# A change to a kernel

A Trainium2 kernel in raw Bass. Each change is traced through the code before it is run; then its result is given, and at the end why.

## The inputs

From the reference program:

~~~python
D_MODEL = 2048
BATCH = 1
SEQ = 256
DEPTH = 1
DN_HEADS = 16
DN_DK = 128
DN_DV = 128
DN_CONV = 4
DN_CHUNK = 64
DN_QK = DN_HEADS * DN_DK
DN_V = DN_HEADS * DN_DV
DA_HEADS = 16
DA_HEAD_DIM = 64
DA_V_DIM = 2 * DA_HEAD_DIM
DA_QK = DA_HEADS * 2 * DA_HEAD_DIM
DA_V = DA_HEADS * DA_V_DIM
Q_BLOCK = 128
D_FF = -(-8 * D_MODEL // (3 * 256)) * 256
DEEPNORM_ALPHA = (2 * DEPTH) ** 0.25
DEEPNORM_BETA = (8 * DEPTH) ** -0.25
LN_EPS = 1e-5
RMS_EPS = 1e-6
IN_SIZES = (DN_QK, DN_QK, DN_V, DN_V, DN_HEADS, DN_HEADS, DA_QK, DA_QK, DA_V, D_MODEL, D_MODEL)
D_IN = sum(IN_SIZES)
kernel_name = 'hybrid_gdn_diffattn_alibi_deepnorm'
_drawn_inputs = setup_inputs
def setup_inputs(seed: int = 0) -> dict:
    key = jax.random.key(seed)
    ks = jax.random.split(key, 16)
    f32 = jnp.float32
    bounds = _partition_bounds()
    def dense(k, shape, fan_in, gain=1.0):
        return jax.random.normal(k, shape, f32) * (gain * fan_in ** -0.5)
    col_scale = np.ones((D_IN,), np.float32)
    col_scale[bounds[2]:bounds[3]] = DEEPNORM_BETA
    col_scale[bounds[8]:bounds[9]] = DEEPNORM_BETA
    x = jax.random.normal(ks[0], (BATCH, SEQ, D_MODEL), f32)
    w_in = dense(ks[1], (DEPTH, D_MODEL, D_IN), D_MODEL) * jnp.asarray(col_scale)
    conv_w = dense(ks[2], (DEPTH, DN_CONV, 2 * DN_QK + DN_V), DN_CONV)
    a_log = jnp.log(jax.random.uniform(ks[3], (DEPTH, DN_HEADS), f32, 1.0, 16.0))
    dt = jnp.exp(jax.random.uniform(ks[4], (DEPTH, DN_HEADS), f32, math.log(1e-3), math.log(1e-1)))
    dt_bias = dt + jnp.log(-jnp.expm1(-dt))
    dn_norm_w = 1.0 + 0.02 * jax.random.normal(ks[5], (DEPTH, DN_DV), f32)
    da_lambda = 0.1 * jax.random.normal(ks[6], (DEPTH, 4, DA_HEAD_DIM), f32)
    da_norm_w = 1.0 + 0.02 * jax.random.normal(ks[7], (DEPTH, DA_V_DIM), f32)
    w_branch_a = dense(ks[8], (DEPTH, DN_V, D_MODEL), DN_V, DEEPNORM_BETA)
    w_branch_b = dense(ks[9], (DEPTH, DA_V, D_MODEL), DA_V, DEEPNORM_BETA)
    w_out = dense(ks[10], (DEPTH, D_MODEL, D_MODEL), D_MODEL, DEEPNORM_BETA)
    ln_g = 1.0 + 0.02 * jax.random.normal(ks[11], (DEPTH, 2, D_MODEL), f32)
    ln_b = 0.02 * jax.random.normal(ks[12], (DEPTH, 2, D_MODEL), f32)
    w_gate = dense(ks[13], (DEPTH, D_MODEL, D_FF), D_MODEL, DEEPNORM_BETA)
    w_up = dense(ks[14], (DEPTH, D_MODEL, D_FF), D_MODEL, DEEPNORM_BETA)
    w_down = dense(ks[15], (DEPTH, D_FF, D_MODEL), D_FF, DEEPNORM_BETA)
    return {'x': x, 'w_in': w_in, 'conv_w': conv_w, 'a_log': a_log, 'dt_bias': dt_bias,
            'dn_norm_w': dn_norm_w, 'da_lambda': da_lambda, 'da_norm_w': da_norm_w,
            'w_branch_a': w_branch_a, 'w_branch_b': w_branch_b, 'w_out': w_out,
            'ln_g': ln_g, 'ln_b': ln_b, 'w_gate': w_gate, 'w_up': w_up, 'w_down': w_down}
def setup_inputs(seed=0):
    import zlib
    import numpy as np
    out = dict(_drawn_inputs(seed))
    spreads = {}
    factors = {'a_log': 3.048, 'dn_norm_w': 8.0, 'da_lambda': 3.354, 'da_norm_w': 8.0}
    for name, (base, spread) in spreads.items():
        noise = np.random.default_rng([zlib.crc32(name.encode()), seed]).standard_normal(out[name].shape)
        drawn = base * np.exp(spread * noise) if base else spread * noise
        out[name] = __import__('jax').numpy.asarray(drawn.astype(out[name].dtype))
    for name, factor in factors.items():
        out[name] = (out[name] * factor).astype(out[name].dtype)
    return out
~~~

## The kernel

This version passes the check below. Parts that the changes do not touch are left out, as marked.

~~~python
import math
from contextlib import ExitStack
import numpy as np
import concourse.bass as bass
from concourse import mybir
F32 = mybir.dt.float32
I32 = mybir.dt.int32
F32R = mybir.dt.float32r
ALU = mybir.AluOpType
ACT = mybir.ActivationFunctionType
X = mybir.AxisListType.X
P = 128
D = 2048
SEQ = 256
TOK = SEQ // P
KC = D // P
HEADS = 16
HB = 4
NB = HEADS // HB
CH = 64
# ... lines 21 to 23 left out
NG = 512
# ... lines 25 to 29 left out
HEAD_SLOTS = [0, 5, 10, 15]
# ... lines 31 to 70 left out
for _n, _w in [("ident", P), ("after", P), ("same", P), ("upto", CH), ("eye", CH), ("incl", CH),
               ("pairs", CH), ("level", LEVELS * CH), ("negdist", 3 * P), ("slopes", HEADS)]:
# ... lines 73 to 86 left out
def build(nc, xT, xrow, weights, w_ab, consts, early, params, lam_in, ln_in, out):
    ctx = ExitStack()
    def sb(name, shape, dt=F32):
        return ctx.enter_context(nc.sbuf_tensor(name, shape, dt))
    def sem(name):
        return ctx.enter_context(nc.semaphore(name))
    with ctx:
        act_x = sb("act_x", [P, 2, KC, SEQ], F32R)
        act_a = sb("act_a", [P, 2, KC, SEQ], F32R)
        dn = ExitStack()
        def tmp(name, shape):
            return dn.enter_context(nc.sbuf_tensor(name, shape, F32))
        cT = tmp("cT", [P, 3, HB, SEQ])
# ... lines 100 to 103 left out
        T = tmp("T", [P, 8, CH])
        Pm = tmp("Pm", [P, 8, CH])
# ... lines 106 to 112 left out
        S = tmp("S", [P, HB, P])
# ... lines 114 to 117 left out
        act_b = sb("act_b", [P, 2, KC, SEQ], F32R)
# ... lines 119 to 131 left out
        sm = sb("sm", [P, 72])
# ... lines 133 to 140 left out
        qT = sb("qT", [P, HB, SEQ])
        kT = sb("kT", [P, HB, SEQ])
        vda = sb("vda", [P, TOK, NG])
        soft = sb("soft", [P, 9 * P])
        pr = soft[:, 0:6 * P].rearrange("p (m n) -> p m n", m=2)
        pT = soft[:, 6 * P:9 * P]
# ... lines 147 to 149 left out
        turned = soft[:, 0:4 * SEQ].rearrange("p (c s) -> p c s", c=4)
# ... lines 151 to 155 left out
        B = [ctx.enter_context(nc.psum_tensor(f"B{i}", [P, NG], F32)) for i in range(4)]
        def c(name):
            a, b = CONST[name]
            return cst[:, a:b]
# ... lines 160 to 163 left out
        B4 = [b[:, :].rearrange("p (h d) -> p h d", h=HB) for b in B]
        B8 = [b[:, :].rearrange("p (h d) -> p h d", h=8) for b in B]
        C8 = [b[:, 0:8 * SB].rearrange("p (h d) -> p h d", h=8) for b in B]
        TT, WT = Pm[:, :, 0:SB], Pm[:, :, SB:CH]
# ... lines 168 to 178 left out
        def conv_in(kind, h):
            if kind:
                return rawT[:, h, :]
            return B[h // 2][:, h % 2 * SEQ:(h % 2 + 1) * SEQ]
        def bc(ap, n):
            return ap.unsqueeze(2).broadcast_to([P, ap.shape[1], n])
        def rep(ap, m):
            return ap.unsqueeze(1).broadcast_to([P, m, ap.shape[1]])
# ... lines 187 to 196 left out
        xres = [b[:, :, :].rearrange("p h s -> p (h s)").rearrange("p (t n) -> p t n", t=TOK) for b in (qT, kT)]
        w_first = flat(AT[:, :, :])[:, 0:NG].rearrange("p (k c) -> p k c", c=2 * HEADS)
        w_ab2 = act_a[:, 0, 0:4, :].rearrange("p a b -> p (a b)").rearrange("p (k c) -> p k c", c=4 * HEADS)
        warm = flat(TTf[:, :, :])
        centre, sums = (flat(QKT[:, :, :])[:, i * P:(i + 1) * P] for i in range(2))
        vtok = flat(kT[:, :, :]).rearrange("p (a q x) -> p a q x", a=4, x=SB)
        turn_v, turn_o, turn_c = (nc.dram_tensor(n, (4, SB, 4, 8 * SB), F32).ap() for n in ("turn_v", "turn_o", "turn_c"))
        moved = flat(qT[:, :, :]).rearrange("p (a q i) -> p a q i", a=4, i=SB)
        rawT = flat(vda[:, :, :]).rearrange("p (h s) -> p h s", h=HB)
        turn_q, turn_w = (nc.dram_tensor(n, (4, SB, 4, 8 * SB), F32).ap() for n in ("turn_q", "turn_w"))
# ... lines 207 to 212 stand in the diff
            return (flat(hraw[:, :, :]) if last_four(jj) else gate_b(1))[:, a * P:b * P]
        def p_rows(jj):
            return p_at(jj, 0, 3)
        def p_spare(jj):
            return p_at(jj, 3, 5)
        def p_land(jj):
            return p_at(jj, 5, 8).rearrange("p (a m i) -> p a m i", a=4, i=SB)
        def o_rows(jj):
            return flat(hraw[:, :, :]) if last_four(jj) else gate_b(0)
        def o_land(jj):
            return landed(qT) if last_four(jj) else gate_b(2).rearrange("p (a q x) -> p a q x", a=4, x=SB)
# ... lines 224 to 226 left out
        xf = [b[:, t, :].rearrange("p (q s) -> p q s", q=4) for b in (hraw, vda) for t in range(TOK)]
# ... lines 228 to 266 left out
        counted = """pe_conv dve_raw dve_conv act_silu dve_cw act_tap
# ... lines 268 to 270 left out
            dve_oh dve_oS pe_oT act_oT dve_oT
            dve_qkT pe_s dve_s1 dve_mx act_exp dve_pd dve_pT pe_pv act_oss dve_oh2 dve_qkS dve_wS
            act_oT2 dve_oT2 dve_m pe_mT dve_turn act_mT dve_mT dve_qs pool_rs dve_ss pool_rinv dve_os pool_os pool_chain conv_chain build_chain scan_chain da_chain gain_chain""".split()
        N = {n: sem(n) for n in once + counted}
# ... lines 275 to 291 left out
        def hi(buf, k, n, t0=0, t1=SEQ):
            return buf[:, 0, bass.ds(k, n), t0:t1]
        def lo(buf, k, n, t0=0, t1=SEQ):
# ... lines 295 to 317 left out
        def _(sp):
# ... lines 319 to 344 left out
            sp.dma_start(vda[:, 0, 0:4 * CH], lam_in).then_inc(const_full, 16)
# ... lines 346 to 352 left out
            for i in range(6):
# ... lines 354 to 356 left out
                if 1 <= i < 5:
                    a = slice((i - 1) * NG, i * NG)
# ... lines 359 to 375 left out
        def _(pe):
            def mm(o, l, r, start=True, stop=True):
                return nc.tensor.matmul(o, l, r, start=start, stop=stop)
            def early_tile(n):
                piece = [i for i, (a, b) in enumerate(XP) if a <= TK * n < b][0]
                for f in range(2):
                    pe.wait_ge((x_hi, x_lo)[f], piece + 1)
                    for k in range(TK):
                        if f == 0:
                            pe.wait_ge(first_hi if n < HALVED and k == 0 else hi_done, n + 1)
                        for t in range(TOK):
                            mm(pg[0][t][:, :], act_x[:, f, TK * n + k, t * P:(t + 1) * P], whi[:, n, k, :],
                               n == f == k == 0, False)
                for k in range(TK):
                    pe.wait_ge(first_lo if n < HALVED and k == 0 else lo_done, n + 1)
                    for t in range(TOK):
                        last = mm(pg[0][t][:, :], act_x[:, 0, TK * n + k, t * P:(t + 1) * P], wlo[:, n, k, :], False, False)
                return last
            def gemm_tile(n, q, a, k0, pair, last):
# ... lines 395 to 400 left out
                for k in range(TK):
                    for t in range(TOK):
# ... lines 403 to 405 left out
                        mm(pg[pair][t][:, :], xh, whi[:, r, k, :], first, False)
                        mm(pg[pair][t][:, :], xh, wlo[:, r, k, :], False, False)
                        end = mm(pg[pair][t][:, :], xl, whi[:, r, k, :], False, last and k == TK - 1)
                end.then_inc(tile_used, 1)
            def half_tile(m, at, x, k0, pair, t, first, last):
                pe.wait_ge(hi_done, m + 1)
                pe.wait_ge(lo_done, m + 1)
                for k in range(TK):
                    xh = x[:, 0, k0 + k, t * P:(t + 1) * P]
                    xl = x[:, 1, k0 + k, t * P:(t + 1) * P]
                    mm(pg[pair][t][:, :], xh, at[0][:, k, :], first and k == 0, False)
                    mm(pg[pair][t][:, :], xh, at[1][:, k, :], False, False)
                    end = mm(pg[pair][t][:, :], xl, at[0][:, k, :], False, last and k == TK - 1)
                return end
            def prologue(s):
                if s in (3, 4):
# ... lines 422 to 424 left out
                    for k in range(8 * (s - 3), 8 * (s - 2)):
# ... lines 426 to 428 left out
                        for f in range(2):
                            last = mm(B[0][0:4 * HEADS, 0:SEQ], w_ab2[:, k, :], act_x[:, f, k, :],
# ... lines 431 to 433 left out
                if s == 5:
# ... lines 435 to 437 left out
                    for t in range(TOK):
                        last = mm(B[1][:, 32 * t:32 * t + 32], oh[0:4 * HEADS, t, :], pz[0:4 * HEADS, 3, :])
                    last.then_inc(N["pe_abT"], 1)
                if s == 8:
                    pe.wait_ge(N["dve_pro"], 1)
                    mm(B[3][:, 0:32], c("same"), g_all[:, :])
                    mm(B[3][:, 32:64], c("after"), g_all[:, :])
                    mm(B[3][:, 64:96], centre, g_all[:, :]).then_inc(N["pe_sc0"], 1)
                if s == 9:
                    pe.wait_ge(N["act_gc"], 1)
                    nc.tensor.transpose(B[3][0:SB, P:2 * P], pz[:, 1, :], ident).then_inc(N["pe_gT"], 1)
# ... lines 449 to 470 left out
            def sub(q):
                return slice(q * SB, (q + 1) * SB)
            def dn_build(j, s):
# ... lines 474 to 481 left out
                if s == 14:
                    pe.wait_ge(N["act_sqk"], 1 + 2 * j + 2)
                    pe.wait_ge(N["dve_ktail"], 1 + j + 1)
                    for t in range(TOK):
                        for h in range(HB):
                            kc = cT[:, 0, h, t * P:(t + 1) * P]
                            last = mm(B4[2 + t][:, h, :], kc, kc)
                    last.then_inc(N["pe_kk"], 1)
                if s in GROW:
                    k = GROW[s]
                    f0, f1 = SB if k == 0 else 0, SB if k == GROWN - 1 else CH
                    pe.wait_ge(N["dve_x"], 1 + GROWN * j + k + 1)
                    waits_end()
                    for i in range(8):
                        for q in range(4):
                            a = sub(q)
                            last = mm(B8[1][a, i, f0:f1], (Tc if k == 0 else Pc)[a, i, :], Pm[a, i, f0:f1])
                    last.then_inc(N["pe_x"], 1)
                if s == OFF_P:
                    pe.wait_ge(N["dve_t"], 1 + 2 * j + 1)
                    waits_end()
                    for i in range(8):
                        for q in (0, 2):
                            last = mm(C8[2][sub(q + 1), i, :], AT[sub(q), i, sub(q + 1)], Tc[sub(q), i, :])
                    last.then_inc(N["pe_p"], 1)
                if s == OFF_T:
                    pe.wait_ge(N["dve_p"], 1 + j + 1)
                    waits_end()
                    for i in range(8):
                        for q in (0, 2):
                            b = sub(q + 1)
                            last = mm(C8[1][sub(q), i, :], Pc[b, i, :], TT[b, i, :])
                    last.then_inc(N["pe_t"], 1)
                if s == OFF_64:
# ... lines 516 to 518 left out
                    for i in range(HB):
                        mm(B8[1][CH:P, i, :], AT[0:CH, i, CH:P], T[0:CH, i, :])
                        last = mm(B8[1][0:CH, HB + i, :], AT[0:CH, HB + i, CH:P], T[0:CH, HB + i, :])
                    last.then_inc(N["pe_p21"], 1)
                if s == OFF_64 + 1:
                    pe.wait_ge(N["act_p21"], 1 + j + 1)
                    waits_end()
                    for i in range(HB):
                        mm(B8[2][0:CH, i, :], Pm[CH:P, i, :], TTf[CH:P, i, CH:P])
                        last = mm(B8[1][0:CH, i, :], Pm[0:CH, HB + i, :], Pm[0:CH, i, :])
                    last.then_inc(N["pe_x21"], 1)
            def dn_scan(j, s, alone=False):
                if s == 0:
                    pe.wait_ge(N["act_silu"], 1 + 3 * j + 3)
                    for t in range(TOK):
                        for h in range(HB):
                            last = mm(B4[3 * t][:, h, :], cT[:, 0, h, t * P:(t + 1) * P], cT[:, 2, h, t * P:(t + 1) * P])
                        last.then_inc(N["pe_kq"], 1)
                s -= SCAN
                if s == 0:
                    pe.wait_ge(N["act_x21"], 1 + j + 1)
                    pe.wait_ge(N["dve_v"], 1 + 2 * j + 1)
                    for h in range(HB):
                        last = mm(B4[1][:, h, :], TTf[:, h, :], vr[:, 0, h, :])
                    last.then_inc(N["pe_z"], 1)
                if s == 1:
                    pe.wait_ge(N["dve_vn"], 1 + 2 * j + 1)
                    pe.wait_ge(N["dve_qk"], 1 + 2 * j + 2)
                    for h in range(HB):
                        last = mm(B4[2][:, h, :], ktail[:, h, :], vn[:, 0, h, :])
                    last.then_inc(N["pe_so"], 1)
                    for h in range(HB):
                        last = mm(B4[3][:, h, :], QKT[:, h, :], vn[:, 0, h, :])
                    last.then_inc(N["pe_so"], 1)
                if s == 2:
                    pe.wait_ge(N["act_s"], 1 + j + 1)
                    for h in range(HB):
                        mm(B4[1][:, h, :], cT[:, 0, h, P:SEQ], S[:, h, :])
                        last = mm(B4[0][:, h, :], cT[:, 2, h, P:SEQ], S[:, h, :])
                    last.then_inc(N["pe_ks"], 1)
                if s == 3:
                    pe.wait_ge(N["dve_r"], 1 + j + 1)
                    for h in range(HB):
                        last = mm(B4[2][:, h, :], TTf[:, HB + h, :], vr[:, 1, h, :])
                    last.then_inc(N["pe_z"], 1)
                if s == 4:
                    pe.wait_ge(N["dve_vn"], 1 + 2 * j + 2)
                    pe.wait_ge(N["act_o0"], 1 + j + 1)
                    for h in range(HB):
                        last = mm(B4[3][:, h, :], QKT[:, HB + h, :], vn[:, 1, h, :])
                    last.then_inc(N["pe_o1"], 1)
                    for t in range(TOK):
                        for h in range(HB):
                            last = nc.tensor.transpose(B4[t][:, h, :], cT[:, 2, h, t * P:(t + 1) * P], ident)
                    last.then_inc(N["pe_qtok"], 1)
                if alone and s in OT_SLOTS:
                    t = OT_SLOTS.index(s)
                    pe.wait_ge(N["dve_oh"], 1 + 2 * j + t + 1)
                    for h in range(HB):
                        last = nc.tensor.transpose(B4[2 + t][:, h, :], od[:, t, h, :], ident)
# ... lines 579 to 605 stand in the diff
                for t in range(TOK):
                    for i in range(4):
                        last = nc.tensor.transpose(B4[t][:, i, :], hraw[:, t, i * P:(i + 1) * P], ident)
                last.then_inc(N["pe_mT"], 1)
            def body(n, g, a, mixes=(), before=None):
                for i in range(4):
                    pair = i % 2
                    pe.wait_ge(evac[pair], g + i // 2)
# ... lines 614 to 621 left out
            for i in range(WARM):
                mm(B[3][:, :], warm[:, 0:P], warm[:, 0:NG])
# ... lines 624 to 712 left out
        def _(act):
# ... lines 714 to 743 left out
            def prologue(s):
# ... lines 745 to 748 left out
                if s == 5:
                    act.wait_ge(N["pe_ab"], 1)
                    copy(oh[0:4 * HEADS, :, :], B[0][0:4 * HEADS, 0:SEQ].rearrange("p (t d) -> p t d", t=TOK)
# ... lines 752 to 755 left out
                    nc.scalar.activation(pz[:, 3, 0:HEADS], par[:, slice(*PARAM["alog"])], ACT.Exp
                                         ).then_inc(N["act_pro"], 1)
                    for t in range(TOK):
                        last = nc.scalar.activation(scal[:, :, 4 * t:4 * t + 4],
                                                    B[1][:, 32 * t:32 * t + HEADS].rearrange("p (j h) -> p j h", h=HB),
# ... lines 761 to 765 left out
                if s == 9:
                    act.wait_ge(N["pe_sc0"], 1)
                    for t in range(TOK):
                        for f, at in (("eg", 0), ("tail", 32)):
                            a0 = SC[f][0] + 4 * t
                            last = nc.scalar.activation(scal[:, :, a0:a0 + 4],
                                                        B[3][:, at + HEADS * t:at + HEADS * t + HEADS]
                                                        .rearrange("p (j h) -> p j h", h=HB), ACT.Exp)
                    last.then_inc(N["act_tot"], 1)
                    for t in range(TOK):
                        by_t = B[3][:, 64 + HEADS * t:64 + HEADS * (t + 1)].rearrange("p (j h) -> p j h", h=HB)
# ... lines 777 to 781 left out
                    copy(sums[0:SB, :], B[3][0:SB, P:2 * P]).then_inc(N["act_gT"], 1)
# ... lines 783 to 817 left out
            def dn_conv(j, s):
                for kind, slots in enumerate(CONV_SLOTS):
# ... lines 820 to 849 left out
            def dn_build(j, s):
# ... lines 851 to 858 left out
                if s == 13:
                    act.wait_ge(N["pe_ktok"], 1 + j + 1)
                    act.wait_ge(N["dve_oh"], 1 + 2 * j)
                    for t in range(TOK):
                        for h in range(HB):
                            i = HB * t + h
                            last = nc.scalar.activation(QKT[:, i, :], B4[3 - 2 * t][:, h, :], ACT.Square,
# ... lines 866 to 871 left out
                if s == OFF_COPY:
                    act.wait_ge(N["dve_t"], 1 + 2 * j + 1)
                    for q in range(4):
                        a = slice(q * SB, (q + 1) * SB)
                        copy(TTf[a, :, a], TT[a])
                    for q in range(2):
                        a = slice(q * SB, (q + 1) * SB)
                        last = copy(T[a, :, a], Tc[a])
                    last.then_inc(N["act_tt"], 1)
                if s == OFF_64:
                    act.wait_ge(N["dve_t"], 1 + 2 * (j + 1))
                    act.wait_ge(N["act_tt"], 1 + j + 1)
                    copy(Pm[0:CH, 0:HB, :], TTf[CH:P, HB:8, CH:P])
                    act.wait_ge(N["pe_p21"], 1 + j + 1)
                    copy(Pm[CH:P, 0:HB, :], B8[1][CH:P, 0:HB, :])
                    copy(Pm[0:CH, HB:8, :], B8[1][0:CH, HB:8, :]).then_inc(N["act_p21"], 1)
                if s == OFF_64 + 1:
                    act.wait_ge(N["pe_x21"], 1 + j + 1)
                    copy(TTf[0:CH, 0:HB, CH:P], B8[2][0:CH, 0:HB, :], -1.0)
                    copy(TTf[0:CH, HB:8, CH:P], B8[1][0:CH, 0:HB, :], -1.0).then_inc(N["act_x21"], 1)
# ... lines 892 to 909 left out
            def dn_scan(j, s, alone=False):
# ... lines 911 to 920 left out
                if s == 5:
                    act.wait_ge(N["dve_o1"], 1 + j + 1)
                    nc.scalar.activation(QKT[:, :, :], od8, ACT.Square).then_inc(N["act_osq"], 1)
                    act.wait_ge(N["pe_qtok"], 1 + j + 1)
                    for t in range(TOK):
                        last = nc.scalar.activation(AT[:, 4 * t:4 * t + 4, :], B4[t], ACT.Square)
# ... lines 927 to 946 left out
            def da_evac(n, i, j, first):
                act.wait_ge(tile_used, n)
                what = ("q", "k", "v", "g")[i] if first else ("g", "q", "k", "v")[i]
                if first and what == "q":
                    act.wait_ge(c_kept, 32 * NB)
                    rows_out(i % 2, lambda t: hraw[:, t, :], scale=CH ** -0.5)
                if first and what == "k":
                    act.wait_ge(N["dve_qkT"], 1 + 1)
                    rows_out(i % 2, lambda t: hraw[:, t, :])
                if not first and what in "qk":
                    which = "qk".index(what)
                    act.wait_ge(N["dve_qkT"], 1 + 2)
# ... lines 959 to 961 left out
                    for t in range(TOK):
                        last = nc.scalar.activation(by_channel[:, t], pg[i % 2][t][:, :].rearrange("p (h b i) -> p h b i", h=HB, b=4),
                                                    ACT.Copy, scale=CH ** -0.5 if what == "q" else 1.0)
# ... lines 965 to 969 left out
                if what == "v":
                    act.wait_ge(N["pe_pv"], 1 + HB * j)
                    rows_out(i % 2, lambda t: vda[:, t, :])
                if what == "g":
                    act.wait_ge(N["dve_oT"], 1 + 2 * NB)
                    rows_out(i % 2, lambda t: gates[:, 0, t, bass.ds(NG * j, NG)])
            def da_mix(j, s):
                for h, s0 in enumerate(HEAD_SLOTS):
                    if s == s0 + 1:
                        act.wait_ge(N["dve_mx"], 1 + HB * j + h + 1)
                        for r, (a, b) in enumerate([(0, P), (P, 3 * P)]):
                            for m in range(2):
                                i = 2 * r + m
                                last = nc.scalar.activation(pr[:, m, a:b], pr[:, m, a:b], ACT.Exp,
                                                            bias=sm[:, 28 + i:29 + i], accum_out=sm[:, 32 + i:33 + i])
                        last.then_inc(N["act_exp"], 1)
                for h, s0 in enumerate(HEAD_SLOTS):
                    if s == PV_SLOTS[h]:
# ... lines 988 to 994 stand in the diff
                for b in range(4):
                    act.dma_start(dst[b * SB:(b + 1) * SB], scratch[:, :, b].rearrange("a x (q i) -> x a q i", i=SB)
                                  ).then_inc(full, 16)
            def qk_back(j, s):
                if s in DA_BACK:
                    which = DA_BACK.index(s)
                    act.wait_ge(q_kept, 16 * (2 * j + which - 1))
                    if which or not isinstance(j, int):
                        act.wait_ge(N["dve_qkS"], 2 * j + which - 1)
# ... lines 1004 to 1009 left out
            def oa_read(b):
                act.wait_ge(w_kept, 16 * (b + 1))
                if isinstance(b, int) and b == NB - 1:
                    act.wait_ge(N["pe_s"], 1 + HEADS)
# ... lines 1014 to 1034 left out
            def gb_evac(n, i):
                act.wait_ge(tile_used, n)
                if i == 0:
                    act.wait_ge(w_kept, 16 * (NB - 1))
                    act.wait_ge(N["dve_qkS"], 1 + 2 * (NB - 1))
# ... lines 1040 to 1076 left out
            def normalize(i, t, cq):
                act.wait_ge(N["act_var"], TOK * i + t + 1)
                yv = y[:, t, cq * NG:(cq + 1) * NG]
                nc.scalar.activation(yv, yv, ACT.Identity, bias=sm[:, 60 + t:61 + t], scale=sm[:, 58 + t:59 + t]
# ... lines 1081 to 1134 left out
            def up(n, g, cnt, place, cq=None):
                first = isinstance(n, int) and n == N_FFN
                for s in range(TPG - 1 if first else 0, 2 * TPG):
# ... lines 1138 to 1141 left out
                    if s == TPG - 1:
# ... lines 1143 to 1146 left out
                        for t in range(TOK):
                            last = nc.scalar.activation(vda[:, t, :], pg[0][t][:, :], ACT.Silu)
                        last.then_inc(evac[0], 1)
            def down(piece, n, g, tiles, buf, cnt, place):
                for s in range(4 * tiles):
# ... lines 1152 to 1159 left out
                    if piece == 2 and s == 3 * tiles:
                        nc.scalar.activation(sm[:, 66:67], sm[:, 56:57], ACT.Sqrt)
            ffn_walk(act, up, down)
            for t in range(TOK):
                act.wait_ge(N["dve_var"], t + 1)
                nc.scalar.activation(sm[:, 58 + t:59 + t], sm[:, 56 + t:57 + t], ACT.Sqrt).then_inc(N["act_root"], 1)
        @block.gpsimd
        def _(pool):
# ... lines 1168 to 1207 left out
            def os_root(i):
                pool.wait_ge(N["dve_os"], 1 + i + 1)
                root(sm[:, 48:50], sm[:, 42:44]).then_inc(N["pool_os"], 1)
# ... lines 1211 to 1224 left out
        def _(dve):
            V = nc.vector
            def tt(o, a, b, op):
                return V.tensor_tensor(o, a, b, op)
# ... lines 1229 to 1232 left out
            def stt(o, a, s, b, op0, op1):
                return V.scalar_tensor_tensor(out=o, in0=a, scalar=s, in1=b, op0=op0, op1=op1)
# ... lines 1235 to 1268 left out
            def prologue(s):
# ... lines 1270 to 1288 left out
                if s == 4:
# ... lines 1290 to 1296 left out
                    V.tensor_reduce(lam[:, :], vda[:, 1, 0:2 * CH].rearrange("p (a d) -> p a d", a=2), X, ALU.add
                                    ).then_inc(N["dve_lam"], 1)
                if s == 5:
                    dve.wait_ge(const_full, 48)
                    dve.wait_ge(N["pe_abT"], 1)
                    for t in range(TOK):
                        pro(tt(pz[:, 0, t * HEADS:(t + 1) * HEADS], B[1][:, 32 * t + HEADS:32 * t + 2 * HEADS], par[:, slice(*PARAM["dt"])],
                               ALU.add))
                    stt(pz[:, 1, :], pz[:, 0, :], -1.0, pz[:, 0, :], ALU.mult, ALU.max).then_inc(N["dve_sc0"], 1)
# ... lines 1306 to 1312 left out
                    for k in range(7, 0, -1):
                        pro(stt(e, e, 2.0 / (2 * k + 1), r2, ALU.add, ALU.mult))
                    pro(stt(e, e, 2.0, r, ALU.add, ALU.mult))
                    pro(stt(e, pz[:, 0, :], 0.0, e, ALU.max, ALU.add))
                    for t in range(TOK):
                        a = slice(t * HEADS, (t + 1) * HEADS)
                        pro(stt(g_all[:, a], e[:, a], -1.0, pz[:, 3, 0:HEADS], ALU.mult, ALU.mult))
                    dve.wait_ge(N["act_lam"], 1)
                    ts(lam[:, 0:1], lam[:, 0:1], lam[:, 1:2], ALU.subtract, LAMBDA_INIT, ALU.add).then_inc(N["dve_pro"], 1)
                if s == 6:
                    dve.wait_ge(N["act_beta"], 1)
                    beta = scal[:, :, slice(*SC["beta"])]
# ... lines 1325 to 1331 left out
            def g_next(j):
                dve.wait_ge(N["act_decay"], 1 + j)
                V.tensor_copy(gcur[:, :].unsqueeze(1), scal[:, bass.ds(j, 1), NCUR:NCUR + 8]).then_inc(N["dve_g"], 1)
            def dn_conv(j, s):
                if s == 4:
                    dve.wait_ge(N["act_tap"], 1 + 6 * j)
                    a0 = PARAM["conv"][0]
                    V.tensor_copy(cw[:, :, :, :].rearrange("p k h c -> p (k h c)").unsqueeze(1),
# ... lines 1340 to 1346 left out
                for kind, slots in enumerate(CONV_SLOTS):
# ... lines 1348 to 1352 left out
                    for back in range(1, CONV):
                        for i in range(2):
                            h = 2 * half + i
                            w = cw[:, kind, h, CONV - 1 - back:CONV - back]
                            dst = cT[:, kind, h, back:SEQ]
                            ins = stt(dst, conv_in(kind, h)[:, 0:SEQ - back], w, dst, ALU.mult, ALU.add)
# ... lines 1359 to 1362 left out
            def v_scaled(j, t):
                tt(vr[:, t].rearrange("p h (a x) -> p h a x", x=SB), by_source(vtok).rearrange("p (h t) a x -> p h t a x", t=TOK)[:, :, t],
                   d_("rinv")[:, HB * t:HB * (t + 1)].unsqueeze(2).unsqueeze(3).broadcast_to([P, HB, 4, SB]), ALU.mult
                   ).then_inc(N["dve_v"], 1)
            def dn_build(j, s, ch):
                if s == 12:
                    ch(V.tensor_copy(cur[:, :].unsqueeze(1), scal[:, bass.ds(j, 1), 0:NCUR]))
                if s == 1 and not isinstance(j, int):
                    g_next(j)
                if s == 13:
                    dve.wait_ge(N["act_sqk"], 1 + 2 * j + 1)
                    tt(ktail[:, :, :], B4[3], bc(s_("tail")[:, 0:HB], P), ALU.mult).then_inc(N["dve_ktail"], 1)
# ... lines 1375 to 1379 left out
                if s == 14:
                    dve.wait_ge(N["act_decay"], 1 + j + 1)
                    dve.wait_ge(N["pe_x21"], 1 + j)
                    ch(tt(AT[:, :, :], decm[:, :, :], bc(d_("e"), P), ALU.mult))
                if s == 15:
# ... lines 1385 to 1389 left out
                    for q in range(4):
                        a = slice(q * SB, (q + 1) * SB)
                        last = tt(WT[a], AT[a, :, a], rep(masks[:, 1, :], 8)[a], ALU.mult)
                    ch(last)
                if s == 16:
                    ch(V.transpose(Tc[:, :, :], rows_apart(WT)))
                    ch(tt(blocks_apart(Pc), blocks_apart(Tc), sel.unsqueeze(1).unsqueeze(3).broadcast_to([P, EB, SB // EB, EB]), ALU.mult))
                    V.tensor_reduce(a8, Pc[:, :, :].rearrange("p g (b x) -> p g x b", x=EB), X, ALU.add)
                    V.tensor_copy(t8, eye8.rearrange("p (r c) -> p r c", c=EB)).then_inc(N["dve_a8"], 1)
                if s == 19:
                    dve.wait_ge(N["pool_t8"], 1 + j + 1)
                    ch(tt(blocks_apart(Pc), t8.unsqueeze(2).broadcast_to([P, EB, SB // EB, EB]),
                          sel.unsqueeze(1).unsqueeze(3).broadcast_to([P, EB, SB // EB, EB]), ALU.mult))
                    ch(V.transpose(rows_apart(TT), Pc[:, :, :]))
                    V.transpose(Tc[:, :, :], TT).then_inc(N["dve_x"], 1)
                if s in GROW:
# ... lines 1406 to 1410 left out
                    else:
                        if k == 0:
                            ch(V.tensor_copy(WT, B8[1][:, :, SB:CH]))
# ... lines 1414 to 1416 left out
                        tt(Pc[:, :, :], Tc[:, :, :], rep(masks[:, k + 4, :], 8), ALU.mult).then_inc(N["dve_x"], 1)
                if s in MASK:
                    i = MASK.index(s)
                    ch(tt(decm[:, 4 * i:4 * i + 4, :], decm[:, 4 * i:4 * i + 4, :], rep(c("same"), 4), ALU.mult))
# ... lines 1421 to 1423 left out
                if s == OFF_T:
                    dve.wait_ge(N["pe_t"], 1 + j + 1)
                    for q in (0, 2):
                        a, b = (slice((q + o) * SB, (q + o + 1) * SB) for o in range(2))
                        ins = ts(TTf[a, :, b], C8[1][a], -1.0, ALU.mult)
                    ch(ins)
                    V.transpose(T[SB:CH, :, 0:SB], TTf[0:SB, :, SB:CH]).then_inc(N["dve_t"], 1)
# ... lines 1431 to 1439 left out
            def dn_scan(j, s, ch, alone=False):
# ... lines 1441 to 1450 left out
                if s == O_SCALED:
                    dve.wait_ge(N["pool_rs"], 1 + j + 1)
                    for t in range(TOK):
                        tt(od[:, t], od[:, t], bc(d_("rs")[:, HB * t:HB * (t + 1)], P), ALU.mult
# ... lines 1455 to 1462 left out
                if not alone and s in O_LO:
                    t = O_LO.index(s)
                    dve.wait_ge(N["act_oT"], 1 + 2 * j + 2)
                    tt(half_of(by_block(lo(act_a, HB * j, HB)), t), half_of(by_source(oT), t),
                       half_of(by_block(hi(act_a, HB * j, HB)), t), ALU.subtract).then_inc(N["dve_oT"], 1)
                s -= SCAN
                if s in (0, 3):
                    t = s // 3
                    dve.wait_ge(N["pe_z"], 1 + 2 * j + t + 1)
                    tt(vn[:, t], B4[1 + t], bc(d_("e")[:, HB * t:HB * (t + 1)], P), ALU.mult).then_inc(N["dve_vn"], 1)
                if s == 2:
                    dve.wait_ge(N["pe_ks"], 1 + j + 1)
                    eg = bc(s_("eg")[:, HB:2 * HB], P)
# ... lines 1476 to 1479 left out
                if s == 3:
                    dve.wait_ge(evac[1], 2 * j + 2)
                    ch(tt(zs8, zs8, rep(par[:, slice(*PARAM["dnw"])], 8), ALU.mult))
# ... lines 1483 to 1485 left out
                if s == 6:
# ... lines 1487 to 1492 left out
                    ch(stt(d_("qs"), d_("os"), 1.0 / P, d_("qs"), ALU.mult, ALU.add))
                    seed(d_("rs"), d_("qs")).then_inc(N["dve_qs"], 1)
                if alone and s - 1 in OT_SLOTS:
                    t = OT_SLOTS.index(s - 1)
                    dve.wait_ge(N["act_oT"], 1 + 2 * j + t + 1)
                    tt(lo(act_a, HB * j, HB, t * P, (t + 1) * P), B4[2 + t],
                       hi(act_a, HB * j, HB, t * P, (t + 1) * P), ALU.subtract).then_inc(N["dve_oT"], 1)
# ... lines 1500 to 1514 left out
                                chained("build_chain", BUILD_LINKS * j, dn_build, j, BUILD_LINKS),
                                lambda s: dn_conv(j, s)])
            def da_mix(j, s, ch):
                if s == 0:
                    a0 = CONST["slopes"][0]
                    ch(V.tensor_copy(sm[:, 44:48].unsqueeze(1), cst[:, a0:a0 + HEADS].rearrange(
                        "p (j h) -> p j h", j=NB)[:, bass.ds(j, 1), :]))
                for h, s0 in enumerate(HEAD_SLOTS):
                    if s == s0:
# ... lines 1524 to 1530 stand in the diff
                        V.tensor_reduce(sm[:, 24:26], pr[:, :, 0:P], X, ALU.max)
                        ch(V.tensor_reduce(sm[:, 26:28], pr[:, :, P:3 * P], X, ALU.max))
                        ts(sm[:, 28:32], sm[:, 24:28], -1.0, ALU.mult).then_inc(N["dve_mx"], 1)
                    if s == s0 + 2:
                        dve.wait_ge(N["act_exp"], 1 + HB * j + h + 1)
                        ch(V.reciprocal(sm[:, 36:40], sm[:, 32:36]))
                        ch(ts(sm[:, 37:40:2], sm[:, 37:40:2], lam[:, 0:1], ALU.mult))
                        for r, (a, b) in enumerate([(0, P), (P, 3 * P)]):
                            ins = ts(pr[:, 1, a:b], pr[:, 1, a:b], sm[:, 37 + 2 * r:38 + 2 * r], ALU.mult)
# ... lines 1540 to 1542 left out
                        for m in range(3):
                            x0, x1 = (pr[:, i, m * P:(m + 1) * P].rearrange("p (b i) -> p b i", i=SB) for i in range(2))
                            r = min(m, 1)
                            ins = stt(p_rows(j).rearrange("p (b m i) -> p m b i", b=4, i=SB)[:, m], x0,
                                      sm[:, 36 + 2 * r:37 + 2 * r], x1, ALU.mult, ALU.subtract)
                        ins.then_inc(N["dve_pd"], 1)
                    if s == s0 + 8:
                        dve.wait_ge(p_full, 64 * (HB * j + h + 1))
                        dve.wait_ge(N["pe_pv"], 1 + HB * j + h)
                        V.transpose(pT.rearrange("p (m a x) -> p a m x", a=4, x=SB), p_land(j)).then_inc(N["dve_pT"], 1)
                for h in range(HB):
                    if s == PV_SLOTS[h]:
                        dve.wait_ge(N["act_oss"], 1 + HB * j + h + 1)
                        ch(ts(sm[:, 42:44], sm[:, 40:42], 1.0 / P, ALU.mult, RMS_EPS, ALU.add))
                        seed(sm[:, 48:50], sm[:, 42:44]).then_inc(N["dve_os"], 1)
                    if s == OH_SLOTS[h]:
# ... lines 1559 to 1566 stand in the diff
                dve.wait_ge(N["dve_oh2"], 1 + HB * (b + 1))
                if last_four(b):
                    dve.wait_ge(p_kept, 16 * HEADS)
                else:
                    dve.wait_ge(N["dve_qkS"], 1 + 2 * (b + 1))
                V.transpose(o_rows(b).rearrange("p (b q x) -> p q b x", b=4, x=SB),
                            oh_all.rearrange("p q (b x) -> p q b x", x=SB)).then_inc(N["dve_wS"], 1)
            def oa_lo(b):
                dve.wait_ge(N["act_oT2"], 1 + b + 1)
# ... lines 1576 to 1585 left out
            def qk_rows(j, s):
                if s in DA_ROWS:
                    which = DA_ROWS.index(s)
                    dve.wait_ge(q_full, 64 * (2 * j + which - 1))
                    dve.wait_ge(N["pe_s"], 1 + HB * j)
                    V.transpose((qT, kT)[which][:, :, :].rearrange("p h (t a x) -> p a (h t) x", t=TOK, x=SB),
                                gate_b(0).rearrange("p (a q i) -> p a q i", a=4, i=SB)).then_inc(N["dve_qkS"], 1)
            def da_turns(s):
                for which, slots in enumerate(DA_TURN_FIRST):
# ... lines 1595 to 1599 left out
                    out = blocks_out((qT, kT)[which][:, :, :])
# ... lines 1601 to 1603 left out
                    if i == 15:
                        ins.then_inc(N["dve_qkT"], 1)
# ... lines 1606 to 1634 left out
            def branch(n, j, turn):
                for s in range(2 * TPG):
# ... lines 1637 to 1648 left out
                    if s == 2 * TPG - 1:
                        dve.wait_ge(tile_used, n + s + 1)
                        for t in range(TOK):
                            ins = tt(vda[:, t, :], pg[1][t][:, :], late[:, bass.ds(TOK * NG * j + NG * t, NG)], ALU.mult)
                        ins.then_inc(evac[1], 1)
                        dve.wait_ge(evac[1], 4 * NB + 2 + j + 1)
                        tt(hraw[:, :, :], hraw[:, :, :], vda[:, :, :], ALU.add).then_inc(N["dve_m"], 1)
# ... lines 1656 to 1659 left out
            for g in range(3):
# ... lines 1661 to 1678 left out
                for t in range(TOK):
                    ins = stt(y[:, t, g * NG:(g + 1) * NG], xres[g % 2][:, t, :], ALPHA, pg[g % 2][t][:, :],
# ... lines 1681 to 1687 left out
            def mean_var(t):
                lnc(V.bn_aggr(lnmv[:, t, :], lnst[:, t, :, :].rearrange("p g s -> p (g s)")))
                lnc(ts(sm[:, 56 + t:57 + t], lnmv[:, t, 1:2], LN_EPS, ALU.add))
                lnc(seed(sm[:, 58 + t:59 + t], sm[:, 56 + t:57 + t]))
            def newton(t):
                a, o, x = sm[:, 64:65], sm[:, 58 + t:59 + t], sm[:, 56 + t:57 + t]
                lnc(stt(a, o, -0.5, o, ALU.mult, ALU.mult))
                lnc(tt(a, a, x, ALU.mult))
                lnc(stt(o, a, 1.5, o, ALU.add, ALU.mult))
            def shift(t):
                stt(sm[:, 60 + t:61 + t], lnmv[:, t, 0:1], -1.0, sm[:, 58 + t:59 + t], ALU.mult, ALU.mult
                    ).then_inc(N["act_var"], 1)
            def finish(t):
                def centre(cq):
                    a = slice(cq * NG, (cq + 1) * NG)
                    return lnc.mark(stt(y[:, t, a], y[:, t, a], lnmv[:, t, 0:1], lnp[:, 0, a], ALU.subtract, ALU.mult))
                o, x, tmp = sm[:, 58 + t:59 + t], sm[:, 56 + t:57 + t], sm[:, 64:65]
# ... lines 1705 to 1713 left out
                k = lnc.mark(stt(tmp, o, -0.5, o, ALU.mult, ALU.mult))
# ... lines 1715 to 1718 left out
                lnc(stt(o, tmp, 1.5, o, ALU.add, ALU.mult))
                for cq in range(4):
                    a = slice(cq * NG, (cq + 1) * NG)
                    stt(y[:, t, a], y[:, t, a], o, lnp[:, 1, a], ALU.mult, ALU.add).then_inc(N["dve_x1"], 1)
# ... lines 1723 to 1739 left out
            def last_group(t):
                yv = y[:, t, 3 * NG:4 * NG]
                ins = stt(yv, xres[1][:, t, :], ALPHA, pg[1][t][:, :], ALU.mult, ALU.add)
# ... lines 1743 to 1859 left out
    same = (i[:, None] // CH == i[None, :] // CH)
# ... lines 1861 to 1895 left out
    at = {"q": 0, "k": qkv, "v": 2 * qkv, "z": 3 * qkv}
# ... lines 1897 to 1947 left out
~~~

## The check

Each version is built for the chip and then run in the instruction-level simulator with its race detector on. The run must end, and the outputs must be finite and agree with the reference within bounds. A version can fail by a data race, a semaphore race, a deadlock, NaN or inf, wrong values, a read of memory that it has not written, or a refusal by the build. The simulator fills memory that was never written with NaN and refuses most reads of bytes that still belong to an earlier tile.

## Change 1, to the kernel above

~~~diff
--- before.py
+++ after.py
@@ -207,6 +207,11 @@
         turn_p = nc.dram_tensor("turn_p", (4, SB, 4, 3 * SB), F32).ap()
         def landed(buf):
             return flat(buf[:, :, :]).rearrange("p (a q x) -> p a q x", a=4, x=SB)
+        SCORED = [(1, 2), (3, 0)]
+        def scored(h, m):
+            return B[SCORED[h % 2][m]]
+        def weighted(h, tok):
+            return B[SCORED[1 - h % 2][tok]][:, 3 * P:4 * P]
         def last_four(jj):
             return isinstance(jj, int) and jj == NB - 1
         def p_at(jj, a, b):
@@ -579,27 +584,29 @@
                     last.then_inc(N["pe_oT"], 1)
             def da_mix(j, s):
                 for h, s0 in enumerate(HEAD_SLOTS):
+                    if s == s0 and h % 2 == 0:
+                        pe.wait_ge(N["dve_qkT"], 1 + 2)
+                        pe.wait_ge(N["dve_qkS"], 1 + 2 * j)
+                        pe.wait_ge(N["dve_s1"], 1 + HB * j + h)
+                        pe.wait_ge(N["dve_oh2"], 1 + HB * j)
+                        pe.wait_ge(N["dve_oT"], 1 + 2 * NB)
+                        for hh in (h, h + 1):
+                            for t in range(TOK):
+                                for m in range(2):
+                                    a = slice(m * CH, (m + 1) * CH)
+                                    last = mm(scored(hh, m)[:, t * P:t * P + (t + 1) * P],
+                                              qT[a, hh, t * P:(t + 1) * P], kT[a, hh, 0:(t + 1) * P])
+                        last.then_inc(N["pe_s"], 2)
+                for h in range(HB):
                     if s == PV_SLOTS[h]:
                         pe.wait_ge(N["dve_pT"], 1 + HB * j + h + 1)
                         pe.wait_ge(N["dve_oh2"], 1 + HB * j + max(h - 1, 0))
+                        pe.wait_ge(N["dve_s1"], 1 + HB * j + h + 2 - (h == HB - 1))
                         pe.wait_ge(N["dve_oT"], 1 + 2 * NB)
-                        o = B[3 if h % 2 == 0 else 0]
-                        mm(o[:, 0:P], pT[:, 0:P], vda[:, 0, h * P:(h + 1) * P])
-                        mm(o[:, P:2 * P], pT[:, P:2 * P], vda[:, 0, h * P:(h + 1) * P], True, False)
-                        mm(o[:, P:2 * P], pT[:, 2 * P:3 * P], vda[:, 1, h * P:(h + 1) * P], False, True
+                        mm(weighted(h, 0), pT[:, 0:P], vda[:, 0, h * P:(h + 1) * P])
+                        mm(weighted(h, 1), pT[:, P:2 * P], vda[:, 0, h * P:(h + 1) * P], True, False)
+                        mm(weighted(h, 1), pT[:, 2 * P:3 * P], vda[:, 1, h * P:(h + 1) * P], False, True
                            ).then_inc(N["pe_pv"], 1)
-                for h, s0 in enumerate(HEAD_SLOTS):
-                    if s == s0:
-                        pe.wait_ge(N["dve_qkT"], 1 + 2)
-                        pe.wait_ge(N["dve_qkS"], 1 + 2 * j)
-                        pe.wait_ge(N["dve_s1"], 1 + HB * j + h)
-                        pe.wait_ge(N["dve_oT"], 1 + 2 * NB)
-                        for t in range(TOK):
-                            for m in range(2):
-                                a = slice(m * CH, (m + 1) * CH)
-                                last = mm(B[1 + m][:, t * P:t * P + (t + 1) * P],
-                                          qT[a, h, t * P:(t + 1) * P], kT[a, h, 0:(t + 1) * P])
-                        last.then_inc(N["pe_s"], 1)
             def turn_rows(cnt, n):
                 pe.wait_ge(N["dve_m"], 1 + cnt + 1)
                 pe.wait_ge(N["dve_mT"], 1 + cnt)
@@ -988,7 +995,7 @@
                         act.wait_ge(N["pe_pv"], 1 + HB * j + h + 1)
                         for t in range(TOK):
                             last = nc.scalar.activation(p_spare(j)[:, t * P:(t + 1) * P],
-                                                        B[3 if h % 2 == 0 else 0][:, t * P:(t + 1) * P], ACT.Square,
+                                                        weighted(h, t), ACT.Square,
                                                         accum_out=sm[:, 40 + t:41 + t])
                         last.then_inc(N["act_oss"], 1)
             def blocks_back(scratch, dst, full):
@@ -1524,7 +1531,7 @@
                         dve.wait_ge(N["pe_s"], 1 + HB * j + h + 1)
                         dve.wait_ge(N["dve_pd"], 1 + HB * j + h)
                         for m in range(2):
-                            ins = stt(pr[:, m, :], c("negdist"), sm[:, 44 + h:45 + h], B[1 + m][:, 0:3 * P],
+                            ins = stt(pr[:, m, :], c("negdist"), sm[:, 44 + h:45 + h], scored(h, m)[:, 0:3 * P],
                                       ALU.mult, ALU.add)
                         ins.then_inc(N["dve_s1"], 1)
                         dve.wait_ge(N["dve_s1"], 1 + HB * j + h + 1)
@@ -1559,8 +1566,8 @@
                         dve.wait_ge(N["pool_os"], 1 + HB * j + h + 1)
                         dve.wait_ge(N["dve_wS"], 1 + j)
                         o = oh_all[:, 2 * h:2 * h + 2, :]
-                        ch(tt(o, B[3 if h % 2 == 0 else 0][:, 0:SEQ].rearrange("p (t d) -> p t d", t=TOK), bc(sm[:, 48:50], P),
-                              ALU.mult))
+                        tt(o[:, 0:1], weighted(h, 0).unsqueeze(1), bc(sm[:, 48:49], P), ALU.mult)
+                        ch(tt(o[:, 1:2], weighted(h, 1).unsqueeze(1), bc(sm[:, 49:50], P), ALU.mult))
                         stt(o, o, 1.0 - LAMBDA_INIT, rep(par[:, slice(*PARAM["daw"])], TOK),
                             ALU.mult, ALU.mult).then_inc(N["dve_oh2"], 1)
             def oa_rows(b):
~~~

### Trace

**Step 1. The hunks.**
- Helpers: `SCORED = [(1, 2), (3, 0)]`. `scored(h, m)` is a whole bank, and `weighted(h, tok)` is columns 384:512 of a bank of the other parity.
- PE `da_mix`: scores for two heads are issued at even `h`, with one `pe_s` increment of 2 and an added wait on `dve_oh2`. The block now precedes the PV block. PV goes to `weighted`, with an added wait on `dve_s1`.
- ACT `da_mix`: Square reads `weighted(h, t)`.
- DVE, scores: `stt` reads `scored(h, m)[:, 0:3 * P]`.
- DVE, output: one `tt` over two tokens becomes two, one per bank.

**Step 2. Bank map.** Even heads score into B1 (m=0) and B2 (m=1), odd heads into B3 and B0. `weighted` for an even head is B3/B0, for an odd head B1/B2. Scores fill 0:128 (t=0) and 128:384 (t=1, `kT[a, hh, 0:256]`). PV fills 384:512. Bytes are disjoint and end at 512 fp32, one 2 KiB bank. DVE reads 0:384, all written.

**Step 3. Accumulation bits.** PV start matmuls clear bits over the whole bank, per the Trainium skill's PSUM page, but not data. Is any open group cut? Score matmuls are single groups with start and stop both true. The two-matmul group in `weighted(h, 1)` is issued back to back, with the `weighted(h, 0)` matmul before it and in another bank. No group is cut.

**Step 4. Row tiles.** Score operands sit at partitions 0:64 and 64:128, which are different row tiles. For each head m=0 and m=1 go to different banks (1 and 2, or 3 and 0), so two row tiles never share a bank. The later full-height PV matmuls use all 128 rows.

**Step 5. Semaphore pe_s.** At h=0 it goes from 1+4j to 3+4j, at h=2 to 5+4j. DVE waits `1 + HB * j + h + 1`: 2, 3, 4, 5 (+4j). All are met, and the increment sits on the last matmul of the pair; matmuls complete in order. `qk_rows` waits 1+4j and `oa_read` waits 1+HEADS=17, both reached only after a full group. Is an increment of 2 legal on a compute instruction? The Trainium skill's overview says compute semaphores step by 1, chiefly in contrast with 16 for DMA. No printed line shows another step of 2 on a compute instruction. This remains a small doubt.

**Step 6. First score pair, h=0.** It now writes B3 and B0 at slot 0. Who may still read them? The previous group's PV readers are Square and the two `tt`. The added `dve_oh2 >= 1 + HB * j` covers all four heads, and each `tt` comes after `pool_os`, itself after `act_oss`. The previous group's `stt` reads are covered by `dve_s1 >= 1 + HB * j`. For j=0 the DeltaNet readers of B0 to B3 are covered by `dve_oT >= 1 + 2 * NB`, kept in both blocks; the B1/B2 scores already relied on it.

**Step 7. Second pair, h=2, slot 10.** It writes all four banks. `dve_s1 >= 1 + 4j + 2` closes the reads of heads 0 and 1. Can `weighted(0)` in B3/B0 be under a read by Square or by the DVE? The wait `dve_oh2 >= 1 + HB * j` does not include head 0 of this group. The answer therefore depends on whether PE issues PV(0) before or after this pair.
- `PV_SLOTS` stands on an omitted line. DVE makes pT at `s0 + 8` = 8, so PV(0) is at slot 8 or later.
- If PV_SLOTS[0] is 10 or more, the new block order puts the pair first even in a shared slot, and no PV reader exists yet.
- If it is 8 or 9, PE score writes to B3/B0 run against Square and `tt` reads: a bank conflict.
The printed lines do not decide it. The move of the score block ahead of PV has an effect only where a slot coincides, which fits `s0 + 10`: 10, 15, 20, 25.

**Step 8. PV with that order.**
- PV(0) writes B3/B0. Waits: `dve_s1` 3+4j, so head 1 is read. Head 3's scores already stand there in 0:384. DVE reads them at slot 15, and at PV_SLOTS[0] the DVE has already waited for `act_oss` of head 0, hence after PV(0) and Square. This holds for slot 10.
- PV(1) writes B1/B2. `dve_s1` 4+4j means head 2 was read. No earlier weighted data of this group is there.
- PV(2) writes B3/B0. `dve_s1` 5+4j covers head 3, and `dve_oh2` 2+4j covers head 0's weighted reads.
- PV(3) writes B1/B2. `dve_s1` 5+4j, with the `- (h == HB - 1)` cap, and `dve_oh2` 3+4j covers head 1.
ACT Square and DVE `stt` in one bank: Square(1) follows PV(1), which follows the `stt` of head 2; Square(2) follows the `stt` of head 3. No overlap.

**Step 9. Deadlock.** PV(1) needs `dve_s1` of head 2, DVE slot 10, which needs `pe_s` 4+4j from PE slot 10 and `dve_pd` of heads 0 and 1, already made. PV(2) needs the `stt` of head 3 at DVE slot 15. Before it DVE waits only on PV(0) and perhaps PV(1), and PV(1) needs only head 2. PE slot 0 of the next group needs the previous group's last `oh2`, whose inputs PE issued earlier. No cycle appears.

**Step 10. DVE output.** `o[:, 0:1]` is [P,1,128], `weighted(h, 0).unsqueeze(1)` the same, and `bc(sm[:, 48:49], P)` [P,1,128]. Each `tt` has one PSUM input, which is legal. The first `tt` is outside `ch`; is its result safe for the next `stt`? The second `tt` lies between, and `ch` orders that one's completion on a strict FIFO queue. The reduce pair on `sm[:, 24:28]` has the same shape of one unmarked instruction before a marked one. The number of `ch` links stays one, so the chain counts hold.

**Step 11. Operand lifetimes.** The operands of the head 1 and head 3 scores are read earlier than before. `dve_qkS >= 1 + 2 * j` covers all heads of qT and kT, and overwriting waits for the full group's `pe_s`. Later PE use of B0/B1 in `turn_rows` waits for `dve_m`, a DVE instruction after the group's `oh2`.

**Step 12. Weighing.** Everything in print closes except the order of PV(0) against the pair at slot 10. A slot below 10 would give a bank race in B3/B0. The riskiest access is that pair's write to B3 and B0; the line that closes it is the placement of the `s == s0 and h % 2 == 0` block ahead of `PV_SLOTS`. The forecast is a pass, with a bank conflict as the main alternative.

Verdict before the run: it passes the check (chance of passing: 66 in 100).

### Result

The version passed the check. It also gave the right result on a Trainium2 chip.

## Why change 1 passed

A near version failed with a data race:

~~~text
PsumBankConflict: PSUM bank conflict (core 0): PE WRITE(B1) and the earlier PE WRITE(B1) both use PSUM bank 5, partitions 0-31, and nothing orders them: the earlier instruction is PE instruction #2829 and engine PE is only synchronized with PE instructions through #2780. PSUM collision: two Tensor Engine matmuls from different row tiles (stationary operands at SBUF partitions 0 and 64, tiling mode 64x128) write the same PSUM bank quadrant (partitions 0-127 and 0-127) without ordering. The PE array runs different row tiles of one tiling mode concurrently; on trn2 this is NRT error 1004 (PSUM_COLLISION) at 4 or more fp32 columns per matmul and silently wrong sums at 1-2 columns.
[cut]
~~~

From that version to this one (the hunks that bear on the fault; 4 others are left out):

~~~diff
--- before.py
+++ after.py
@@ -208,9 +208,9 @@
         def landed(buf):
             return flat(buf[:, :, :]).rearrange("p (a q x) -> p a q x", a=4, x=SB)
-        def scored(h):
-            near = B[1][:, h % 2 * 2 * P:(h % 2 + 1) * 2 * P]
-            return [b.rearrange("p (m s) -> p m s", m=2) for b in (near, B[0 if h % 2 else 2][:, :])]
-        def weighted(h):
-            return B[3][:, h % 2 * SEQ:(h % 2 + 1) * SEQ]
+        SCORED = [(1, 2), (3, 0)]
+        def scored(h, m):
+            return B[SCORED[h % 2][m]]
+        def weighted(h, tok):
+            return B[SCORED[1 - h % 2][tok]][:, 3 * P:4 * P]
         def last_four(jj):
             return isinstance(jj, int) and jj == NB - 1
@@ -604,6 +595,17 @@
                                 for m in range(2):
                                     a = slice(m * CH, (m + 1) * CH)
-                                    last = mm(scored(hh)[t][:, m, :], qT[a, hh, t * P:(t + 1) * P], kT[a, hh, 0:(t + 1) * P])
+                                    last = mm(scored(hh, m)[:, t * P:t * P + (t + 1) * P],
+                                              qT[a, hh, t * P:(t + 1) * P], kT[a, hh, 0:(t + 1) * P])
                         last.then_inc(N["pe_s"], 2)
+                for h in range(HB):
+                    if s == PV_SLOTS[h]:
+                        pe.wait_ge(N["dve_pT"], 1 + HB * j + h + 1)
+                        pe.wait_ge(N["dve_oh2"], 1 + HB * j + max(h - 1, 0))
+                        pe.wait_ge(N["dve_s1"], 1 + HB * j + h + 2 - (h == HB - 1))
+                        pe.wait_ge(N["dve_oT"], 1 + 2 * NB)
+                        mm(weighted(h, 0), pT[:, 0:P], vda[:, 0, h * P:(h + 1) * P])
+                        mm(weighted(h, 1), pT[:, P:2 * P], vda[:, 0, h * P:(h + 1) * P], True, False)
+                        mm(weighted(h, 1), pT[:, 2 * P:3 * P], vda[:, 1, h * P:(h + 1) * P], False, True
+                           ).then_inc(N["pe_pv"], 1)
             def turn_rows(cnt, n):
                 pe.wait_ge(N["dve_m"], 1 + cnt + 1)
~~~

The easiest break is two row tiles in one bank. `qT[a, hh, ...]` and `kT[a, hh, ...]` start at partition 0 for m=0 and at 64 for m=1, and the PE may run those tiles concurrently. The message and the Trainium skill's PSUM page give the same rule: different row tiles of one tiling mode must not write one bank quadrant at once, and queue order alone does not separate them.

`SCORED = [(1, 2), (3, 0)]` with `scored(hh, m)` keeps them apart. Even heads put m=0 in B1 and m=1 in B2, odd heads B3 and B0, so within a score pair every bank receives a single row tile.

The near version chose the bank by token. `scored(hh)[t][:, m, :]` with t=0 put both m of a head into B1, in different columns. Its message names B1 and stationary operands at partitions 0 and 64. The head and token are not named; t=0 is likely, since only `near` uses B1.

Using all four banks for scores brings PV into the same banks. Columns 384:512 stay clear of the scores' 0:384. The `dve_s1` wait before the PV of head h holds it until DVE has read the scores of head h + 1, which use its target banks (for the last head, until the scores of head 3 are read). It does not cover head 3's scores at the PV of head 0; step 8 orders those through DVE's wait on `act_oss`. `dve_oh2` at `1 + HB * j` holds the first pair behind the previous group's readers. The old kernel was safe from the row-tile fault through `B[1 + m]`.

The trace in hindsight. The forecast was right. Step 4 decided it: m=0 and m=1 go to different banks, exactly what the near version lacked. Recounted, PV waits on `dve_s1` at 3, 4, 5, 5 and `pe_s` reaches 3 then 5 (each +4j), as written. Step 7 rested on the unprinted `PV_SLOTS`, and its slot 10 was a guess; the pass shows no conflict there but does not reveal the slot. Step 9's "perhaps PV(1)" and step 11's place for `dve_m` also leaned on lines left out. The doubt in step 5 over an increment of 2 is settled for this kernel: the build took it, and the chip run gave the right result. Step 12 named the pair's order as riskiest, while the near run failed on the row tiles.

To carry over. When score matmuls whose operands start at partitions 0 and 64 are moved to other PSUM banks, list the bank for each row tile and check that no two row tiles of one tiling mode write one bank quadrant without a wait or an explicit drain between them, even in disjoint columns.
